# A change to a kernel

A Trainium2 kernel in raw Bass for eight cores. Each change is traced through the code before it is run; then its result is given, and at the end why.

## The inputs

From the reference program:

~~~python
D_MODEL = 1024
BATCH = 1
SEQ = 256
DEPTH = 1
HEAD_DIM = 64
N_HEADS_DIL = 8
N_HEADS_SB = 8
D_DIL = N_HEADS_DIL * HEAD_DIM
D_SB = N_HEADS_SB * HEAD_DIM
D_MIX = D_DIL + D_SB
DIL_PATTERNS = ((128, 1), (512, 4), (2048, 16))
Q_BLOCK = 128
ROPE_THETA = 500000.0
ROPE_DIM = HEAD_DIM // 4
N_MEM = 256
MEM_HEADS = 4
MEM_HEAD_DIM = 128
D_MEM_ATTN = MEM_HEADS * MEM_HEAD_DIM
PEER_HEADS = 8
PEER_NKEYS = 128
PEER_N_EXPERTS = PEER_NKEYS * PEER_NKEYS
PEER_DKEY = 256
PEER_TOPK = 16
PEER_TOKEN_BLOCK = 128
EPS = 1e-6
POS_OFFSET_MAX = 1024
kernel_name = "hybrid_dilated_stickbreaking_peer_block"
_drawn_inputs = setup_inputs
def setup_inputs(seed: int = 0) -> dict:
    key = jax.random.key(seed)
    ks = jax.random.split(key, 24)
    f32 = jnp.float32
    def nrm(k, shape, scale):
        return jax.random.normal(k, shape, f32) * scale
    def gain(k, shape):
        return 1.0 + 0.02 * jax.random.normal(k, shape, f32)
    x = jax.random.normal(ks[0], (BATCH, SEQ, D_MODEL), f32)
    mem = jax.random.normal(ks[1], (BATCH, N_MEM, D_MODEL), f32)
    offset = jax.random.randint(ks[2], (BATCH, 1), 0, POS_OFFSET_MAX, dtype=jnp.int32)
    positions = (offset + jnp.arange(SEQ, dtype=jnp.int32)[None, :]).astype(jnp.int32)
    return {
        "x": x,
        "mem": mem,
        "positions": positions,
        "norm_mix_g": gain(ks[3], (DEPTH, D_MODEL)),
        "w_in": nrm(ks[4], (DEPTH, D_MODEL, 3 * D_MIX), D_MODEL ** -0.5),
        "qnorm_g_dil": gain(ks[5], (DEPTH, HEAD_DIM)),
        "knorm_g_dil": gain(ks[6], (DEPTH, HEAD_DIM)),
        "out_norm_g_dil": gain(ks[7], (DEPTH, D_DIL)),
        "out_norm_g_sb": gain(ks[8], (DEPTH, D_SB)),
        "w_out": nrm(ks[9], (DEPTH, D_MIX, D_MODEL), D_MIX ** -0.5),
        "norm_mem_g": gain(ks[10], (DEPTH, D_MODEL)),
        "norm_memtok_g": gain(ks[11], (DEPTH, D_MODEL)),
        "w_q_mem": nrm(ks[12], (DEPTH, D_MODEL, D_MEM_ATTN), D_MODEL ** -0.5),
        "w_kv_mem": nrm(ks[13], (DEPTH, D_MODEL, 2 * D_MEM_ATTN), D_MODEL ** -0.5),
        "qnorm_g_mem": gain(ks[14], (DEPTH, MEM_HEAD_DIM)),
        "knorm_g_mem": gain(ks[15], (DEPTH, MEM_HEAD_DIM)),
        "w_o_mem": nrm(ks[16], (DEPTH, D_MEM_ATTN, D_MODEL), D_MEM_ATTN ** -0.5),
        "norm_ffn_g": gain(ks[17], (DEPTH, D_MODEL)),
        "w_q_peer": nrm(ks[18], (DEPTH, D_MODEL, PEER_HEADS * PEER_DKEY), D_MODEL ** -0.5),
        "peer_sub_keys": nrm(ks[19], (DEPTH, PEER_HEADS, 2, PEER_NKEYS, PEER_DKEY // 2), (PEER_DKEY // 2) ** -0.5),
        "peer_u": nrm(ks[20], (DEPTH, PEER_N_EXPERTS, D_MODEL), D_MODEL ** -0.5),
        "peer_v": nrm(ks[21], (DEPTH, PEER_N_EXPERTS, D_MODEL), 0.25),
    }
def setup_inputs(seed=0):
    import zlib
    import numpy as np
    out = dict(_drawn_inputs(seed))
    spreads = {}
    factors = {'qnorm_g_dil': 4.009,
     'knorm_g_dil': 4.029,
     'out_norm_g_dil': 4.088,
     'out_norm_g_sb': 4.352,
     'norm_mem_g': 8.0,
     'norm_memtok_g': 8.0,
     'qnorm_g_mem': 8.0,
     'knorm_g_mem': 8.0,
     'norm_ffn_g': 30.22}
    for name, (base, spread) in spreads.items():
        noise = np.random.default_rng([zlib.crc32(name.encode()), seed]).standard_normal(out[name].shape)
        drawn = base * np.exp(spread * noise) if base else spread * noise
        out[name] = __import__('jax').numpy.asarray(drawn.astype(out[name].dtype))
    for name, factor in factors.items():
        out[name] = (out[name] * factor).astype(out[name].dtype)
    return out
~~~

## The kernel

This version passes the check below. Parts that the changes do not touch are left out, as marked.

~~~python
from contextlib import ExitStack
import numpy as np
import concourse.bass as bass
import concourse.mybir as mybir
F32 = mybir.dt.float32
F32R = mybir.dt.float32r
I32 = mybir.dt.int32
U32 = mybir.dt.uint32
ALU = mybir.AluOpType
ACT = mybir.ActivationFunctionType
AX = mybir.AxisListType.X
CORES = 8
P = 128
D = 1024
SEQ = 256
OWN = SEQ // CORES
REP = P // OWN
PARTS = 2 * OWN
NT = SEQ // P
KD = D // P
HD = 64
NH = 8
ROPE = HD // 4
HALF = ROPE // 2
MH, MHD = 4, 128
PH, TOPK = 8, 16
NKEY = 128
EPS = 1e-6
EARLY = [(0, 1, 0, 8), (1, 1, 0, 4), (2, 2, 0, 2), (4, 4, 0, 1)]
LATE = [(0, 1, 8, 8), (1, 1, 4, 4), (2, 2, 2, 3), (4, 4, 1, 2), (8, 8, 0, 1)]
NEARLY = sum(n * m for _, n, _, m in EARLY)
NCAND = NEARLY + sum(n * m for _, n, _, m in LATE)
assert all(any(a <= i < a + n and b <= j < b + m for a, n, b, m in EARLY + LATE)
           for i in range(TOPK) for j in range(TOPK) if (i + 1) * (j + 1) <= TOPK)
def placed(blocks, first):
    sizes = [n * m for _, n, _, m in blocks]
    return [(block, first + sum(sizes[:i])) for i, block in enumerate(blocks)]
EARLY, LATE = placed(EARLY, 0), placed(LATE, NEARLY)
WINDOWS, DILATIONS = (128, 512, 2048), (1, 4, 16)
LOWEST = -3.0e38
MASKED = -1.0e30
TWO_PI_PARTS = (6.28125, 0.0019340515136718750, float(2 * np.pi - 6.28125 - 0.0019340515136718750))
MAGIC = 1.5 * 2.0 ** 23
PI_SAFE = 3.1415925
(Q_B, K_B, K_A, Q_A, V_B, V_A, K_MEM, OUT0, OUT1, V_MEM, Q_MEM, O_MEM, PEER0, PEER1, PEER2, PEER3) = range(16)
ORDER = [(u, a) for u in (K_B, Q_B, K_A, Q_A) for a in range(2)]
ORDER += [(u, a) for u in (V_B, V_A, K_MEM) for a in range(2)]
ORDER += [(u, a) for a in (1, 0) for u in (OUT0, OUT1)]
ORDER += [(V_MEM, 0), (Q_MEM, 0), (Q_MEM, 1), (V_MEM, 1)]
ORDER += [(u, a) for u in (O_MEM, PEER0, PEER1, PEER2, PEER3) for a in range(2)]
PLACE = {half: n for n, half in enumerate(ORDER)}
NW = len(ORDER)
WHALF = 2048
WSLOTS = 6
HI_SLOTS = 5
SPLIT = range(NW - 2)
DVE_LO = [1, 3, 4, 7, 8, 17, 18, 21, 23, 25, 27, 29]
POOL_LO = [n for n in SPLIT if n not in DVE_LO]
COLS = 2 * TOPK
GROUP = 4
SPANS = [(j, j + GROUP) for j in range(0, COLS - GROUP, GROUP)] + [(j, j + 2) for j in range(COLS - GROUP, COLS, 2)]
SPAN_OF = {j: m for m, (first, last) in enumerate(SPANS) for j in range(first, last)}
GATHERS = [("u", j) for j in range(GROUP)]
for j in range(COLS):
    GATHERS += [("u", j + GROUP)] * (j + GROUP < COLS) + [("v", j)]
GATHERS[-14:] = [("u", 27), ("v", 23), ("u", 28), ("v", 24), ("v", 25), ("u", 29), ("v", 26), ("u", 30), ("v", 27),
                 ("v", 28), ("u", 31), ("v", 29), ("v", 30), ("v", 31)]
assert len(set(GATHERS)) == 2 * COLS
PICKED = [0, 1, 2] + list(range(GROUP, COLS + 1, GROUP))
BETWEEN = 1
GATHER_AT = {what: n for n, what in enumerate(GATHERS)}
FIRST_SLOTS = 8
GSLOTS = FIRST_SLOTS + WSLOTS * 2
CONST = {}
_at = 0
for _name, _n in (("same_token", OWN), ("taps", SEQ),
                  ("untapped", SEQ), ("earlier", NT * OWN), ("not_earlier", NT * OWN), ("later", NT * SEQ),
                  ("iota_cand", NCAND)):
    CONST[_name] = slice(_at, _at + _n)
    _at += _n
NCONST = _at
class Signal:
    def __init__(self, sem):
        self.sem, self.n = sem, 0
    def on(self, ins):
        ins.then_inc(self.sem, 1)
        self.n += 1
        return self.n
def hybrid_layer(nc, x, mem, pos, weights, keys, ffn_gain_row, cols, head_gains, consts, u_rows, v_rows, out):
    with ExitStack() as ctx:
        def sb(name, shape, dt=F32):
            return ctx.enter_context(nc.sbuf_tensor(name, shape, dt))
        def sem(name):
            return ctx.enter_context(nc.semaphore(name))
        def room_twice(name, width, parts):
            typed, end = [], 0
            with ExitStack() as room:
                for part, first, n in parts:
                    if first > end:
                        room.enter_context(nc.sbuf_tensor(f"before_{part}", [P, first - end], F32))
                    typed.append(room.enter_context(nc.sbuf_tensor(part, [P, n], F32R)))
                    end = first + n
            return sb(name, [P, width]), typed
        X0 = WSLOTS * WHALF
        room, (*ring_lo, x_hi, x_lo, m_hi, m_lo) = room_twice(
            "room", X0 + 4 * KD * SEQ,
            [(f"ring_lo{s}", s * WHALF, WHALF) for s in range(WSLOTS)]
            + [(name, X0 + i * KD * SEQ, KD * SEQ) for i, name in enumerate(("x_hi", "x_lo", "m_hi", "m_lo"))])
        ring = [room[:, s * WHALF:(s + 1) * WHALF] for s in range(WSLOTS)]
        x_hi, x_lo, m_hi, m_lo = (part[:].rearrange("p (k t) -> p k t", k=KD) for part in (x_hi, x_lo, m_hi, m_lo))
        gathered = [room[:, (X0 + s * D if s < FIRST_SLOTS else (s - FIRST_SLOTS) * D):][:, 0:D] for s in range(GSLOTS)]
        w_hi = [sb(f"w_hi{s}", [P, WHALF], F32R) for s in range(HI_SLOTS)]
        own = sb("own", [P, KD, 2, OWN], F32R)
        own_mem = sb("own_mem", [P, MH, 2, OWN], F32R)
# ... lines 115 to 126 left out
        def constant(name):
            return const[:, CONST[name]]
# ... lines 129 to 133 left out
        later_r = sb("later_r", [P, NT * SEQ], F32R)
        iota_cand = constant("iota_cand")
        eps = sb("eps", [P, 1])
        gain = sb("gain", [P, 2 + 5 * KD + HALF + P])
# ... lines 138 to 155 left out
        PAIR = P + 2 * OWN
        BLOCK = P + OWN
# ... lines 158 to 164 left out
        def places():
            at_ = [0]
            def take(*shape):
                n = int(np.prod(shape))
                at_[0] += n
                assert at_[0] <= stage.shape[1], at_[0]
                part = stage[:, at_[0] - n:at_[0]]
                names = [f"d{i}" for i in range(len(shape))]
                return part.rearrange(f"p ({' '.join(names)}) -> p {' '.join(names)}", **dict(zip(names, shape)))
            return take
        take = places()
# ... lines 176 to 183 left out
        scores = take(2, 2, NKEY)
        top_val, top_id = take(2, 2, TOPK), take(2, 2, TOPK)
        top_pos = take(2, 2, TOPK).bitcast(U32)
        cand_val, cand_id = take(2, NCAND), take(2, NCAND)
        best, best_at = take(2, TOPK), take(2, TOPK)
        best_pos = take(2, TOPK).bitcast(U32)
        qp_pad = take(2, 2, 4, BLOCK)
        expert, gate = take(2, TOPK), take(2, TOPK)
        match = junk[:, 0:TOPK * NCAND].rearrange("p (k c) -> p k c", k=TOPK)
        expert_i = sb("expert_i", [P, 2, TOPK], I32)
        dots = sb("dots", [P, COLS])
        acts = sb("acts", [P, COLS])
        spread = k_memt.rearrange("p c t -> p (c t)").rearrange("p (j t) -> p j t", t=OWN)
        ps = ctx.enter_context(nc.psum_tensor("ps", [P, 8, 512], F32))
        def bank(b, n=1):
            return ps[:, b:b + n, :].rearrange("p b n -> p (b n)")
# ... lines 200 to 243 left out
        cand_grid_ready = sem("cand_grid_ready")
        experts_ready, best_centred, gates_exp = sem("experts_ready"), sem("best_centred"), sem("gates_exp")
        gather_done = [sem(f"gather_done{s}") for s in range(GSLOTS)]
        dots_done, gelu_done, spread_ready, v_used = (
            sem("dots_done"), sem("gelu_done"), sem("spread_ready"), sem("v_used"))
        out_ready, stored = sem("out_ready"), sem("stored")
        dve_step, act_step, pool_step = sem("dve_step"), sem("act_step"), sem("pool_step")
        block = ctx.enter_context(nc.Block())
        def hi_of(n):
            return w_hi[n % HI_SLOTS][:].rearrange("p (k n) -> p k n", k=4)
        def lo_of(n):
            return ring_lo[n % WSLOTS][:].rearrange("p (k n) -> p k n", k=4)
        def raw_of(n):
            return ring[n % WSLOTS].rearrange("p (k n) -> p k n", k=4)
        def w_done(u, a=1):
            return PLACE[u, a] + 1
        def pair_sums(engine, dst, src, pairs, at_):
            a, n, b, m = pairs
            return engine.tensor_tensor(dst[:, at_:at_ + n * m].rearrange("p (a b) -> p a b", a=n),
                                        src[:, 0, a:a + n].unsqueeze(2).broadcast_to([P, n, m]),
                                        src[:, 1, b:b + m].unsqueeze(1).broadcast_to([P, n, m]), ALU.add)
        def group_out(b, par):
            rows = slice(par * HD, (par + 1) * HD)
            return ps[rows, b, 0:8 * OWN].rearrange("p (c q t) -> p c q t", c=4, q=2)[:, :, par, :]
        PART_OF = {Q_B: 0, Q_A: 1, OUT0: 0, OUT1: 1, Q_MEM: 0, PEER0: 0, PEER1: 1, PEER2: 0, PEER3: 1}
        BANK_OF = {Q_B: 4, Q_A: 4, OUT0: 0, OUT1: 3, Q_MEM: 0, PEER0: 6, PEER1: 7, PEER2: 1, PEER3: 2}
        STICK_BANK = {OUT0: 4, OUT1: 5}
        @block.sync
        def _(sp):
            def load_weights(first, last):
                for n in range(first, last):
                    if n >= WSLOTS:
                        sp.wait_ge(w_used, n - WSLOTS + 1)
                    sp.dma_start(ring[n % WSLOTS], weights[n]).then_inc(w_loaded[n % WSLOTS], 16)
# ... lines 278 to 299 left out
        def _(pool):
            step = Signal(pool_step)
            def chain(ins):
                pool.wait_ge(pool_step, step.on(ins))
            pool.memset(eps[:], EPS).then_inc(eps_ready, 1)
            pool.memset(ones[:], 1.0).then_inc(pads_ready, 1)
# ... lines 306 to 320 left out
            for pairs, at_ in EARLY:
                if pairs[1] > 1 and pairs[3] > 1:
                    pair_sums(pool, cand_id[:, 0], top_id[:, 0], pairs, at_).then_inc(cand_grid_ready, 1)
            for n, (table, j) in enumerate(GATHERS):
                if table == "u" and j in PICKED:
                    pool.wait_ge(experts_ready, PICKED.index(j) + 1)
                if n == FIRST_SLOTS:
                    pool.wait_ge(w_used, NW)
# ... lines 329 to 331 left out
                pool.indirect_dma_start(
                    out=gathered[n % GSLOTS], out_offset=None, in_=(u_rows if table == "u" else v_rows),
                    in_offset=bass.IndirectOffsetOnAxis(ap=expert_i[:, j // TOPK, j % TOPK:j % TOPK + 1].bitcast(U32), axis=0),
                ).then_inc(gather_done[n % GSLOTS], 16)
        @block.tensor
        def _(pe):
            def parts_ready(n):
                if n in DVE_LO:
                    pe.wait_ge(dve_lo_ready, DVE_LO.index(n) + 1)
                else:
                    pe.wait_ge(pool_lo_ready, POOL_LO.index(n) + 1)
            def project_rows(u, a, b, parts, tiles=(0, 1)):
                n = PLACE[u, a]
                hi, lo = parts
                parts_ready(n)
                for t in tiles:
                    for k in range(4):
                        for m, (x_, w) in enumerate(((hi, hi_of(n)), (hi, lo_of(n)), (lo, hi_of(n)))):
                            ins = pe.matmul(bank(b + t), x_[:, 4 * a + k, t * P:(t + 1) * P], w[:, k, :],
                                            start=(a == 0 and k == 0 and m == 0), stop=(a == 1 and k == 3 and m == 2))
                if tiles[-1] == NT - 1:
                    ins.then_inc(w_used, 1)
                return ins
            def project_cols(u, a, b):
                n = PLACE[u, a]
                for m, (w, x_) in enumerate(((hi_of(n), x_hi), (hi_of(n), x_lo), (lo_of(n), x_hi))):
# ... lines 358 to 364 left out
                    for c in range(4):
                        for k in range(4):
                            ins = pe.matmul(ps[:, b + c // 2, (c % 2) * SEQ:][:, 0:SEQ],
                                            w[:, k, c * P:(c + 1) * P], x_[:, 4 * a + k, :],
                                            start=(a == 0 and c % 2 == 0 and k == 0 and m == 0),
                                            stop=(a == 1 and k == 3 and m == 2), skip_group_check=True)
                ins.then_inc(w_used, 1)
            def project_own(u, a, b, first, last):
                n = PLACE[u, a]
                parts_ready(n)
                for k in range(4):
                    for m, w in enumerate((hi_of(n), lo_of(n))):
                        ins = pe.matmul(ps[0:PARTS, b, :], own[:, 4 * a + k].rearrange("p w t -> p (w t)"), w[:, k, :],
                                        start=(first and k == 0 and m == 0), stop=(last and k == 3 and m == 1))
                ins.then_inc(w_used, 1)
            def project_own_unit(u):
                for a in range(2):
                    project_own(u, a, BANK_OF[u], a == 0, a == 1)
            def project_own_as_is(u, a):
                n, b = PLACE[u, a], BANK_OF[u]
                pe.wait_ge(w_loaded[n % WSLOTS], 16 * (n // WSLOTS + 1))
                for k in range(4):
                    ins = pe.matmul(ps[0:OWN, b, :], turned[:, 4 * a + k, :], raw_of(n)[:, k, :],
                                    start=(a == 0 and k == 0), stop=(a == 1 and k == 3))
                ins.then_inc(w_used, 1)
            def join_rows(part, b):
                return pe.matmul(bank(b), sum_parts, part, start=True, stop=True)
            def join_turned(part, out_):
                return pe.matmul(out_, part, sum_parts[:, 0:OWN], start=True, stop=True)
            def turn_sums(parts_, b, taken_):
                for k in range(KD):
                    if k % 4 == 0:
                        pe.wait_ge(taken_[k // 4], 1)
                    ins = join_turned(parts_[:, k // 4, (k % 4) * P:][:, 0:P], ps[:, b + k // 4, k % 4 * OWN:][:, 0:OWN])
                    if k % 4 == 3:
                        ins.then_inc(own_turned, 1)
            def sums_of_squares(n, b):
                pe.wait_ge(squares_joined, n)
                pe.matmul(ps[0:PARTS, b, 0:1], square_sums, ones[:], start=True, stop=True).then_inc(o_summed, 1)
            def turn_rows(src, t, b, done):
                for k in range(KD):
                    ins = pe.transpose(ps[:, b + k // 4, (k % 4) * P:][:, 0:P], src[:, t, k * P:(k + 1) * P], ident[:])
                    if k % 4 == 3:
                        ins.then_inc(done, 1)
            def keep_warm(n, b):
                for _ in range(n):
                    pe.matmul(ps[:, b, 0:P], ident[:], ident[:], start=True, stop=True)
# ... lines 412 to 435 left out
            for a in range(NT):
                for c in range(4):
                    ins = pe.matmul(ps[:, 0, a * SEQ + c * 2 * OWN:][:, 0:2 * OWN], k_bt[:, c, a * P:(a + 1) * P],
                                    qb_pad[:, c, :], start=(a == 0 and c == 0), stop=True, skip_group_check=True)
            ins.then_inc(b_scores, 1)
            project_own_unit(Q_A)
# ... lines 442 to 451 left out
            for a in range(NT):
                for s in range(NT):
                    for part in (soft_hi, soft_lo):
                        ins = pe.matmul(ps[:, 0, a * SEQ:(a + 1) * SEQ], later_r[:, s * SEQ + a * P:][:, 0:P],
                                        part[:, s * SEQ:(s + 1) * SEQ], start=False, stop=(s == 1 and part is soft_lo),
                                        skip_group_check=True)
            ins.then_inc(b_summed, 1)
# ... lines 459 to 562 left out
            for n in range(2):
                for a in range(2):
                    i = PLACE[O_MEM, a]
                    for k in range(2):
                        for m, w in enumerate((hi_of(i), lo_of(i))):
                            ins = pe.matmul(ps[0:PARTS, 2 + n, :], own_mem[:, 2 * a + k].rearrange("p w t -> p (w t)"),
                                            w[:, 2 * k + n, :], start=(a == 0 and k == 0 and m == 0),
                                            stop=(a == 1 and k == 1 and m == 1))
                    if n == 1:
# ... lines 572 to 577 left out
            def peer_queries(n):
                pe.wait_ge(taken[PEER0 + n], 1)
                if n >= 2:
                    pe.wait_ge(qp_ready, n - 1)
                for b in range(4):
                    out_ = ps[:, (4, 3)[n % 2], b * OWN:(b + 1) * OWN]
                    if n < 3:
                        ins = join_turned(parts_sb[:, n % 2, b * P:(b + 1) * P], out_)
                    else:
                        ins = pe.transpose(out_, parts_sb[0:OWN, 1, b * P:(b + 1) * P], ident[0:OWN, 0:OWN])
                ins.then_inc(qp_turned, 1)
            def peer_scores(half):
                for g in range(4):
                    pe.wait_ge(qp_ready, 2 * half + g // 2 + 1)
                    for w in range(2):
                        flat = qp_pad[:, half, w].rearrange("p g n -> p (g n)")
                        ins = pe.matmul(ps[:, half, w * NKEY:(w + 1) * NKEY], flat[:, g * P:(g + 1) * P],
                                        key_rows[:, (half * 4 + g) * 2 + w, :], start=(g == 0 and w == 0), stop=(g == 3),
                                        skip_group_check=True)
                ins.then_inc(key_scores, 1)
# ... lines 598 to 624 left out
        def _(act):
            step = Signal(act_step)
            def chain(ins):
                act.wait_ge(act_step, step.on(ins))
            def root(col, n, rows, done, scale=1.0, mean=None):
                mean = mean_of[0:rows, col:col + n] if mean is None else mean
                chain(act.activation(root_of[0:rows, col:col + n], mean, ACT.Ln, bias=eps[0:rows, :], scale=scale))
                act.activation(root_of[0:rows, col:col + n], root_of[0:rows, col:col + n], ACT.Exp,
                               scale=-0.5).then_inc(done, 1)
            def squares(src, col, width, done, scratch):
                rows = src.shape[0]
                chain(act.activation(scratch, src, ACT.Square, scale=float(width) ** -0.5,
                                     accum_out=mean_of[0:rows, col:col + 1]))
                root(col, 1, rows, done)
            def group_squares(b, at_):
                for par in range(2):
                    rows = slice(par * HD, (par + 1) * HD)
                    act.activation(squared[rows, at_:at_ + 4 * PARTS].rearrange("p (c r t) -> p c r t", c=4, r=2),
                                   group_out(b, par).unsqueeze(2).broadcast_to([HD, 4, 2, OWN]), ACT.Square,
                                   scale=(NH * HD) ** -0.5).then_inc(o_squared, 1)
            asked = [0]
            def root_of_sums(col, n, rows, width):
                asked[0] += 1
                act.wait_ge(sums_ready, asked[0])
                root(col, n, rows, roots_ready, 1.0 / width)
            def weights_hi(first, last):
                for n in range(first, last):
                    if n == 1:
                        act.wait_ge(w_hi_ready, 1)
                    act.wait_ge(w_loaded[n % WSLOTS], 16 * (n // WSLOTS + 1))
                    if n >= HI_SLOTS:
                        act.wait_ge(w_used, n - HI_SLOTS + 1)
                    act.activation(hi_of(n), raw_of(n), ACT.Copy).then_inc(w_hi_ready, 1)
            def turned_hi(dst, gains, a, t, b):
                for k in range(4):
                    ins = act.activation(dst[:, 4 * a + k, t * P:(t + 1) * P], ps[:, b, k * P:(k + 1) * P], ACT.Copy,
                                         scale=gains[:, 4 * a + k:4 * a + k + 1])
                return ins
            def mem_hi(t):
                for a in range(2):
                    act.wait_ge(m_turned, 2 * t + a + 1)
                    turned_hi(m_hi, mem_gain, a, t, 6 + a).then_inc(m_hi_ready, 1)
            def x_part_hi(a, t):
                act.wait_ge(x_turned, 2 * t + a + 1)
                turned_hi(x_hi, x_gain, a, t, 2 * t + a).then_inc(x_hi_ready, 1)
            def own_hi(first, last):
                act.activation(own[:, first:last, 0, :], turned[:, first:last], ACT.Copy).then_inc(own_hi_ready, 1)
            def take_part(u, scale=1.0):
                act.wait_ge(w_used, w_done(u))
                act.activation(parts_sb[:, PART_OF[u], :], ps[0:PARTS, BANK_OF[u], :], ACT.Copy, scale=scale).then_inc(taken[u], 1)
            def take_rows(u, dst, b):
                act.wait_ge(w_used, w_done(u))
                act.activation(dst.rearrange("p t n -> p (t n)"), bank(b, 2), ACT.Copy).then_inc(taken[u], 1)
# ... lines 678 to 703 left out
            for par in range(2):
                rows = slice(par * HD, (par + 1) * HD)
                act.activation(qb_pad[rows, :, par * OWN:(par + 1) * OWN],
                               ps[rows, 5, 0:4 * OWN].rearrange("p (c t) -> p c t", c=4), ACT.Copy,
# ... lines 708 to 737 left out
            for par in range(2):
                rows = slice(par * HD, (par + 1) * HD)
                act.activation(qa_pad[rows, :, :, par * OWN:(par + 1) * OWN],
                               ps[rows, 1, 0:4 * OWN].rearrange("p (g c t) -> p g c t", g=2, c=2),
# ... lines 742 to 773 left out
            act.activation(squared[:, 0:KD * PARTS].rearrange("p (k r t) -> p k r t", k=KD, r=2),
                           mixed.unsqueeze(2).broadcast_to([P, KD, 2, OWN]), ACT.Square,
                           scale=D ** -0.5).then_inc(h_squared, 1)
            root_of_sums(44, NT * MH, P, MHD)
# ... lines 778 to 792 left out
            act.activation(mprobs[:], ps[:, 4, 0:SEQ], ACT.Exp, bias=peak[:, 4:5], scale=root_of[:, 16:17],
                           accum_out=peak[:, 5:6]).then_inc(m_exp, 1)
            act.wait_ge(w_used, w_done(V_MEM))
            act.activation(v_mem[:, 1, :], bank(7), ACT.Copy).then_inc(taken[V_MEM], 1)
# ... lines 797 to 805 left out
            def take_queries(n):
                act.wait_ge(qp_turned, n + 1)
                act.wait_ge(pads_ready, 5)
                half = n // 2
                for w in range(2):
                    ins = act.activation(
                        qp_pad[:, half, w, 2 * (n % 2):2 * (n % 2) + 2, 0:OWN],
                        ps[:, (4, 3)[n % 2], 0:4 * OWN].rearrange(
                            "p (g w t) -> p g w t", g=2, w=2)[:, :, w, :], ACT.Copy)
                ins.then_inc(qp_ready, 1)
# ... lines 816 to 821 left out
            for late, blocks in enumerate((EARLY, LATE)):
                act.wait_ge(ids_ready, late + 1)
                for (a, n, b, m), at_ in blocks:
                    if not late and n > 1 and m > 1:
                        continue
                    sums = cand_id[:, 0, at_:at_ + n * m].rearrange("p (a b) -> p a b", a=n)
                    for i in range(min(n, m)):
                        if n <= m:
# ... lines 830 to 842 left out
            def gates(half):
                act.wait_ge(best_centred, half + 1)
                act.wait_ge(h_scaled, 2)
                act.activation(gate[:, half, :], gate[:, half, :], ACT.Exp, scale=root_of[:, 15:16],
                               accum_out=peak[:, 6 + half:7 + half]).then_inc(gates_exp, 1)
            def gelu(m):
                first, last = SPANS[m]
                act.wait_ge(dots_done, last)
                act.activation(acts[:, first:last], dots[:, first:last], ACT.Gelu).then_inc(gelu_done, 1)
            gates(0)
            for m in range(BETWEEN):
# ... lines 854 to 858 left out
        def _(dve):
            step = Signal(dve_step)
            def chain(ins):
                dve.wait_ge(dve_step, step.on(ins))
            def settle():
                dve.wait_ge(dve_step, step.n)
            def shifted_means(col, n, rows, scale=1.0):
                step.on(dve.tensor_scalar(shifted[0:rows, col:col + n], mean_of[0:rows, col:col + n], scale, EPS,
                                          ALU.mult, ALU.add))
            def newton(col, n, rows, done=None):
                a, y, t = (part[0:rows, col:col + n] for part in (shifted, root_of, newton_tmp))
                settle()
                chain(dve.scalar_tensor_tensor(t, a, -0.5, y, ALU.mult, ALU.mult))
                chain(dve.tensor_tensor(t, t, y, ALU.mult))
                ins = dve.scalar_tensor_tensor(y, t, 1.5, y, ALU.add, ALU.mult)
                if done is not None:
                    ins.then_inc(done, 1)
                else:
                    chain(ins)
            asked = [0]
            def inverse_root(col, n, rows, width):
                asked[0] += 1
                dve.wait_ge(sums_ready, asked[0])
                shifted_means(col, n, rows, 1.0 / width)
                dve.wait_ge(roots_ready, asked[0])
                newton(col, n, rows)
            def weights_lo(n):
                dve.wait_ge(w_hi_ready, SPLIT.index(n) + 1)
                dve.tensor_tensor(lo_of(n), raw_of(n), hi_of(n).bitcast(F32), ALU.subtract).then_inc(dve_lo_ready, 1)
            def turned_lo(hi, lo, gains, a, t, b):
                for k in range(4 * a, 4 * a + 4):
                    at_ = (slice(None), k, slice(t * P, (t + 1) * P))
                    ins = dve.scalar_tensor_tensor(lo[at_], ps[:, b, k % 4 * P:(k % 4 + 1) * P], gains[:, k:k + 1],
                                                   hi[at_].bitcast(F32), ALU.mult, ALU.subtract)
                return ins
            def mem_lo(t):
                for a in range(2):
                    dve.wait_ge(m_hi_ready, 2 * t + a + 1)
                    turned_lo(m_hi, m_lo, mem_gain, a, t, 6 + a).then_inc(m_lo_ready, 1)
            def x_part_lo(a, t):
                dve.wait_ge(x_hi_ready, NT * a + t + 1)
                turned_lo(x_hi, x_lo, x_gain, a, t, 2 * t + a).then_inc(x_lo_ready, 1)
            def own_lo(n, first, last):
                dve.wait_ge(own_hi_ready, n)
                dve.tensor_tensor(own[:, first:last, 1, :], turned[:, first:last], own[:, first:last, 0, :].bitcast(F32),
                                  ALU.subtract).then_inc(own_ready, 1)
            def group_gained(b, first):
                for par in range(2):
                    rows = slice(par * HD, (par + 1) * HD)
                    dve.tensor_tensor(turned[rows, first:first + 4], group_out(b, par),
                                      mixed_gain[rows, first:first + 4].unsqueeze(2).broadcast_to([HD, 4, OWN]),
                                      ALU.mult).then_inc(o_gained, 1)
            def group_scale(n, col, b):
                dve.wait_ge(o_rooted, n)
                step.on(dve.tensor_scalar(shifted[0:PARTS, col:col + 1], ps[0:PARTS, b, 0:1], EPS, None, ALU.add))
                newton(col, 1, PARTS, o_scaled)
            def join_squares(first, blocks):
                src = squared[:, first:first + blocks * PARTS]
                dve.tensor_reduce(square_sums, src.rearrange("p (c q) -> p q c", c=blocks), AX,
                                  ALU.add).then_inc(squares_joined, 1)
            for t in range(NT):
                dve.wait_ge(x_rooted, t + 1)
# ... lines 921 to 934 left out
            for t in range(NT):
                step.on(dve.tensor_scalar(angle[:, 0, t * HALF:(t + 1) * HALF], freq, posf[:, t:t + 1], None, ALU.mult))
            settle()
            full, turns, rest = (angle[:, i, :] for i in range(3))
            for c in range(2):
                chain(dve.tensor_scalar(turns, full, float(1 / (2 * np.pi)), 0.25 * (1 - c), ALU.mult, ALU.add))
                chain(dve.tensor_scalar(turns, turns, MAGIC, None, ALU.add))
                chain(dve.tensor_scalar(turns, turns, MAGIC, None, ALU.subtract))
                chain(dve.scalar_tensor_tensor(rest, turns, -TWO_PI_PARTS[0], full, ALU.mult, ALU.add))
                chain(dve.scalar_tensor_tensor(rest, turns, -TWO_PI_PARTS[1], rest, ALU.mult, ALU.add))
                chain(dve.scalar_tensor_tensor(rest, turns, -TWO_PI_PARTS[2], rest, ALU.mult, ALU.add))
                chain(dve.tensor_scalar(rest, rest, float(np.pi / 2) * (1 - c), PI_SAFE, ALU.add, ALU.min))
                ins = dve.tensor_scalar(cossin[:, c].rearrange("p t f -> p (t f)"), rest, -PI_SAFE, None, ALU.max)
                if c:
                    ins.then_inc(angles, 1)
# ... lines 950 to 962 left out
            def norm_and_turn(rows, np_, tiles, w, col, ready):
# ... lines 964 to 967 left out
                chain(dve.tensor_tensor(sq, flat, flat, ALU.mult))
                dve.tensor_reduce(mean_of[0:np_, col:col + n], sq.rearrange("p (g d) -> p g d", d=HD), AX,
                                  ALU.add).then_inc(sums_ready, 1)
                inverse_root(col, n, np_, HD)
                chain(dve.tensor_tensor(heads, heads, root_of[0:np_, col:col + n].unsqueeze(2).broadcast_to([np_, n, HD]),
                                        ALU.mult))
                chain(dve.tensor_tensor(heads, heads, hgain[0:np_, w, :].unsqueeze(1).broadcast_to([np_, n, HD]), ALU.mult))
                four = [rope_tmp[0:np_, i, 0:n * HALF].rearrange("p (t h f) -> p t h f", h=NH, f=HALF) for i in range(4)]
                by_tile = rows.rearrange("p t (h d) -> p t h d", d=HD)
                for t in range(tiles):
                    x1, x2 = by_tile[:, t, :, 0:HALF], by_tile[:, t, :, HALF:ROPE]
                    cos, sin = (cossin[0:np_, c, t, :].unsqueeze(1).broadcast_to([np_, NH, HALF]) for c in range(2))
                    for i, (a, b) in enumerate(((x1, cos), (x2, sin), (x2, cos), (x1, sin))):
                        step.on(dve.tensor_tensor(four[i][:, t], a, b, ALU.mult))
                settle()
                x1, x2 = by_tile[:, :, :, 0:HALF], by_tile[:, :, :, HALF:ROPE]
                for t in range(tiles):
                    step.on(dve.tensor_tensor(x1[:, t], four[0][:, t], four[1][:, t], ALU.subtract))
                    ins = dve.tensor_tensor(x2[:, t], four[2][:, t], four[3][:, t], ALU.add)
                    if t < tiles - 1:
                        step.on(ins)
                settle()
                ins.then_inc(ready, 1)
            dve.wait_ge(loaded_const, 16)
            dve.wait_ge(b_log, 1)
            by_head = soft.rearrange("p (a h t) -> p a h t", a=NT, h=NH)
            chain(dve.scalar_tensor_tensor(soft, bank(0), 0.0, soft, ALU.max, ALU.add))
            dve.tensor_tensor(by_head, by_head, earlier.unsqueeze(2).broadcast_to([P, NT, NH, OWN]),
                              ALU.mult).then_inc(b_soft, 1)
            dve.wait_ge(b_soft_hi, 1)
# ... lines 998 to 1002 left out
            dve.tensor_tensor(stick.rearrange("p (a h t) -> p a h t", a=NT, h=NH),
                              bank(0).rearrange("p (a h t) -> p a h t", a=NT, h=NH),
                              not_earlier.unsqueeze(2).broadcast_to([P, NT, NH, OWN]), ALU.add).then_inc(b_masked, 1)
            dve.wait_ge(qa_taken, 1)
            norm_and_turn(q_a.unsqueeze(1), OWN, 1, 0, 36, qa_normed)
            mem_lo(1)
            dve.wait_ge(a_scores, 1)
            for g in range(2):
                chain(dve.tensor_tensor(probs[:, g, :], ps[:, 1, g * SEQ:(g + 1) * SEQ], untapped, ALU.add))
                chain(dve.tensor_reduce(peak[:, g:g + 1], probs[:, g, :], AX, ALU.max))
                dve.tensor_scalar(peak[:, g:g + 1], peak[:, g:g + 1], -HD ** -0.5, None, ALU.mult).then_inc(a_max, 1)
            for g in range(2):
                dve.wait_ge(a_exp, g + 1)
                total = peak[:, 2 + g:3 + g]
                chain(dve.scalar_tensor_tensor(probs[:, g, :], probs[:, g, :], 1.0, taps, ALU.mult, ALU.mult,
                                               accum_out=total))
                chain(dve.reciprocal(total, total))
                dve.tensor_scalar(probs[:, g, :], probs[:, g, :], total, None, ALU.mult).then_inc(a_probs, 1)
# ... lines 1021 to 1035 left out
            for n, u in enumerate((OUT0, OUT1)):
                dve.wait_ge(behind_taken, n + 1)
                dve.wait_ge(w_used, PLACE[u, 0] + 1)
                dve.scalar_tensor_tensor(out_parts[:, n, :], ps[0:PARTS, BANK_OF[u], :], root_of[0:PARTS, 13:14], out_parts[:, n, :],
                                         ALU.mult, ALU.add).then_inc(taken[u], 1)
            dve.wait_ge(taken[K_MEM], 1)
            flat = k_mem.rearrange("p t n -> p (t n)")
            heads = k_mem.rearrange("p t (h d) -> p (t h) d", d=MHD)
            chain(dve.tensor_tensor(junk[:], flat, flat, ALU.mult))
            dve.tensor_reduce(mean_of[:, 44:44 + NT * MH], junk[:].rearrange("p (g d) -> p g d", d=MHD), AX,
                              ALU.add).then_inc(sums_ready, 1)
            def add_to_h():
                for n in range(2):
                    dve.wait_ge(out_joined, n + 1)
                    at_ = slice(n * 512, (n + 1) * 512)
                    dve.tensor_tensor(h[:, at_], h[:, at_], ps[:, 4 + n, :], ALU.add).then_inc(h_ready, 1)
            def gained(n, b, gains):
                for a in range(2):
                    four = slice(4 * a, 4 * a + 4)
                    dve.wait_ge(own_turned, 2 * (n - 1) + a + 1)
                    chain(dve.tensor_tensor(mixed[:, four], ps[:, b + a, 0:4 * OWN].rearrange("p (k t) -> p k t", k=4),
                                            h_turned[:, four], ALU.add))
                    dve.tensor_tensor(turned[:, four], mixed[:, four], gains[:, four].unsqueeze(2).broadcast_to([P, 4, OWN]),
                                      ALU.mult).then_inc(turned_ready, 1)
                    if n == 2:
# ... lines 1061 to 1067 left out
            inverse_root(44, NT * MH, P, MHD)
            dve.tensor_tensor(heads, heads, root_of[:, 44:44 + NT * MH].unsqueeze(2).broadcast_to([P, NT * MH, MHD]),
                              ALU.mult).then_inc(mk_normed, 1)
            dve.wait_ge(h_rooted, 1)
            step.on(dve.tensor_scalar(shifted[0:PARTS, 14:15], ps[0:PARTS, 3, 0:1], EPS, None, ALU.add))
            newton(14, 1, PARTS, h_scaled)
            weights_lo(21)
# ... lines 1075 to 1082 left out
            dve.wait_ge(mq_rooted, 1)
            step.on(dve.tensor_scalar(shifted[:, 16:17], ps[:, 3, 0:1], EPS, None, ALU.add))
            newton(16, 1, P)
            dve.wait_ge(m_scores, 1)
            chain(dve.tensor_reduce(peak[:, 4:5], ps[:, 4, 0:SEQ], AX, ALU.max))
            dve.scalar_tensor_tensor(peak[:, 4:5], peak[:, 4:5], -1.0, root_of[:, 16:17], ALU.mult,
                                     ALU.mult).then_inc(m_max, 1)
# ... lines 1090 to 1092 left out
            dve.wait_ge(m_probs_turned, 1)
            dve.tensor_copy(mprobs_t[:].rearrange("p s t -> p (s t)"), ps[:, 5, 0:SEQ]).then_inc(m_probs_t, 1)
            dve.wait_ge(m_out_hi, 1)
            dve.tensor_tensor(own_mem[:, :, 1, :], ps[:, 1, 0:MH * OWN].rearrange("p (c t) -> p c t", c=MH),
                              own_mem[:, :, 0, :].bitcast(F32), ALU.subtract).then_inc(m_out_ready, 1)
            weights_lo(25)
            dve.wait_ge(m_added, 1)
            dve.tensor_tensor(out_parts[:, 0, :], ps[0:PARTS, 2, :], out_parts[:, 0, :], ALU.add).then_inc(taken[O_MEM], 1)
            dve.wait_ge(w_used, w_done(O_MEM))
            dve.tensor_tensor(out_parts[:, 1, :], ps[0:PARTS, 3, :], out_parts[:, 1, :], ALU.add).then_inc(mem_added, 1)
            gained(2, 0, ffn_gain)
            weights_lo(27)
            weights_lo(29)
            def first_eight(rows, values, places):
                for row, val in zip(rows, values):
                    step.on(dve.max(val[:, 0:8], row))
                settle()
                for row, val, place in zip(rows, values, places):
                    step.on(dve.max_index(place[:, 0:8], val[:, 0:8], row))
                settle()
            def next_eight(rows, rest, values, places):
                for row, left, val in zip(rows, rest, values):
                    step.on(dve.match_replace(left, val[:, 0:8], row, LOWEST))
                settle()
                for row, val in zip(rest, values):
                    step.on(dve.max(val[:, 8:16], row))
                settle()
                for row, val, place in zip(rest, values, places):
                    step.on(dve.max_index(place[:, 8:16], val[:, 8:16], row))
                settle()
            def candidates(dst, src, blocks):
                for pairs, at_ in blocks:
                    step.on(pair_sums(dve, dst, src, pairs, at_))
            def number(half, eight):
                at_ = slice(8 * eight, 8 * eight + 8)
                chain(dve.tensor_copy(top_id[:, half, :, at_], top_pos[:, half, :, at_]))
                ins = dve.tensor_scalar(top_id[:, half, 0, at_], top_id[:, half, 0, at_], float(NKEY), None, ALU.mult)
                if half == 0:
                    ins.then_inc(ids_ready, 1)
                else:
                    chain(ins)
                    candidates(cand_id[:, half], top_id[:, half], (EARLY, LATE)[eight])
            def take_experts(half, eight):
                at_, n = slice(8 * eight, 8 * eight + 8), (NEARLY, NCAND)[eight]
                chain(dve.tensor_copy(best_at[:, half, at_], best_pos[:, half, at_]))
                for first, last in zip(PICKED, PICKED[1:]):
                    if first == 0 or (half, eight) != (first // TOPK, first % TOPK // 8):
                        continue
                    group = slice(first % TOPK, first % TOPK + last - first)
                    for k in range(group.start, group.stop):
                        step.on(dve.scalar_tensor_tensor(match[:, k, 0:n], iota_cand[:, 0:n], best_at[:, half, k:k + 1],
                                                         cand_id[:, half, 0:n], ALU.is_equal, ALU.mult,
                                                         accum_out=expert[:, half, k:k + 1]))
                    settle()
                    dve.tensor_copy(expert_i[:, half, group], expert[:, half, group]).then_inc(experts_ready, 1)
            def choose(half):
                dve.wait_ge(key_scores, half + 1)
                two = range(2)
                raw = [ps[:, half, w * NKEY:(w + 1) * NKEY] for w in two]
                rest = [scores[:, half, w, :] for w in two]
                lists = [top_val[:, half, w, :] for w in two], [top_pos[:, half, w, :] for w in two]
                sums, places = cand_val[:, half], [best_pos[:, half]]
                first_eight(raw, *lists)
                number(half, 0)
                if half == 0:
                    dve.wait_ge(ids_ready, 1)
                    chain(dve.tensor_tensor(expert[:, 0, 0:1], top_id[:, 0, 0, 0:1], top_id[:, 0, 1, 0:1], ALU.add))
                    dve.tensor_copy(expert_i[:, 0, 0:1], expert[:, 0, 0:1]).then_inc(experts_ready, 1)
                candidates(sums, top_val[:, half], EARLY)
                settle()
                first_eight([sums[:, 0:NEARLY]], [best[:, half]], places)
                if half == 0:
                    dve.wait_ge(cand_id_ready, 3)
                    dve.wait_ge(cand_grid_ready, 1)
                take_experts(half, 0)
                next_eight(raw, rest, *lists)
                number(half, 1)
                candidates(sums, top_val[:, half], LATE)
                settle()
                next_eight([sums], [sums], [best[:, half]], places)
                if half == 0:
                    dve.wait_ge(cand_id_ready, 10)
                take_experts(half, 1)
                dve.tensor_scalar(gate[:, half], best[:, half], best[:, half, 0:1], None,
                                  ALU.subtract).then_inc(best_centred, 1)
            def finish_gates(half):
                dve.wait_ge(gates_exp, half + 1)
                chain(dve.reciprocal(peak[:, 6 + half:7 + half], peak[:, 6 + half:7 + half]))
                chain(dve.tensor_scalar(gate[:, half], gate[:, half], peak[:, 6 + half:7 + half], None, ALU.mult))
            def dot_group(m):
                for j in range(*SPANS[m]):
                    n = GATHER_AT["u", j]
                    dve.wait_ge(gather_done[n % GSLOTS], 16 * (n // GSLOTS + 1))
                    dve.scalar_tensor_tensor(gathered[n % GSLOTS], gathered[n % GSLOTS], 1.0, x_rep, ALU.mult, ALU.mult,
                                             accum_out=dots[:, j:j + 1]).then_inc(dots_done, 1)
            def weigh_group(m):
                at_ = slice(*SPANS[m])
                n = at_.stop - at_.start
                dve.wait_ge(gelu_done, m + 1)
                chain(dve.tensor_tensor(acts[:, at_], acts[:, at_],
                                        gate.rearrange("p h k -> p (h k)")[:, at_], ALU.mult))
                dve.tensor_tensor(spread[:, at_, :], same_token.unsqueeze(1).broadcast_to([P, n, OWN]),
                                  acts[:, at_].unsqueeze(2).broadcast_to([P, n, OWN]),
                                  ALU.mult).then_inc(spread_ready, 1)
            choose(0)
# ... lines 1198 to 1211 left out
            for m in range(BETWEEN, len(SPANS)):
                dot_group(m)
                weigh_group(m)
            for n, (summed, count) in enumerate(((half_summed, 1), (v_used, COLS))):
                dve.wait_ge(summed, count)
                at_ = slice(n * 512, (n + 1) * 512)
                dve.tensor_tensor(out_rows[:, at_], h[0:OWN, at_], ps[0:OWN, 5 + n, :], ALU.add).then_inc(out_ready, 1)
def core_constants(core):
    c = np.zeros((P, NCONST), np.float32)
# ... lines 1221 to 1223 left out
    back = token[p % OWN][:, None] - token[None, :]
    taps = sum(((back >= 0) & (back <= w) & (back % d == 0)).astype(np.float32) for w, d in zip(WINDOWS, DILATIONS))
    c[:, CONST["taps"]] = taps
    c[:, CONST["untapped"]] = np.where(taps == 0, MASKED, 0)
    key = token.reshape(NT, P).T[:, :, None]
    before = (key < token[:OWN]).reshape(P, NT * OWN)
    c[:, CONST["earlier"]] = before
    c[:, CONST["not_earlier"]] = np.where(before, 0, MASKED)
    c[:, CONST["later"]] = -(key >= token).astype(np.float32).reshape(P, NT * SEQ)
    c[:, CONST["iota_cand"]] = np.arange(NCAND)
    return c
def kernel(x, mem, positions, norm_mix_g, w_in, qnorm_g_dil, knorm_g_dil, out_norm_g_dil, out_norm_g_sb, w_out,
# ... lines 1236 to 1239 left out
    def blocks(w, n):
        k, c = w.shape[0] // P, w.shape[1] // n
        return w.reshape(k, P, n, c).transpose(2, 1, 0, 3)
    w_in, w_kv = np.asarray(w_in)[0], np.asarray(w_kv_mem)[0]
    units = dict(zip((Q_A, K_A, V_A, Q_B, K_B, V_B), blocks(w_in, 6)))
    units.update(zip((K_MEM, V_MEM), blocks(w_kv, 2)))
    units.update(zip((OUT0, OUT1), blocks(np.asarray(w_out)[0], 2)))
    units[Q_MEM] = blocks(np.asarray(w_q_mem)[0], 1)[0]
    units[O_MEM] = blocks(np.asarray(w_o_mem)[0], 1)[0]
    units.update(zip((PEER0, PEER1, PEER2, PEER3), blocks(np.asarray(w_q_peer)[0], 4)))
    weights = np.stack([np.split(units[u], 2, axis=1)[a].reshape(P, WHALF) for u, a in ORDER])
    keys = np.ascontiguousarray(np.asarray(peer_sub_keys)[0].reshape(2 * PH, NKEY, P).transpose(2, 0, 1)).reshape(P, WHALF)
    mixed_g = np.concatenate([np.asarray(out_norm_g_dil)[0], np.asarray(out_norm_g_sb)[0]])
    freq = np.float32(500000.0) ** (-np.arange(0, ROPE, 2, dtype=np.float32) / np.float32(ROPE))
    cols = np.concatenate([np.asarray(qnorm_g_mem).T, np.asarray(knorm_g_mem).T,
                           np.asarray(norm_mem_g)[0].reshape(KD, P).T, np.asarray(norm_ffn_g)[0].reshape(KD, P).T,
                           mixed_g.reshape(KD, P).T, np.asarray(norm_mix_g)[0].reshape(KD, P).T,
                           np.asarray(norm_memtok_g)[0].reshape(KD, P).T,
                           np.broadcast_to(freq, (P, HALF)),
                           (np.arange(P)[:, None] % OWN == np.arange(P) % OWN).astype(np.float32)], axis=1)
    head_gains = np.concatenate([np.asarray(qnorm_g_dil), np.asarray(knorm_g_dil)], axis=0)
# ... lines 1261 to 1269 left out
    ap = {n: nc.dram_tensor(n, a.shape, mybir.dt.from_np(a.dtype), kind="ExternalInput").ap()
          for n, a in in_maps[0].items()}
    out = nc.dram_tensor("out", (OWN, D), F32, kind="ExternalOutput").ap()
    hybrid_layer(nc, out=out, **ap)
    r = run_bass_kernel_spmd(nc, in_maps, core_ids=list(range(CORES)))
    return np.concatenate([r.results[c]["out"] for c in range(CORES)], axis=0).reshape(1, SEQ, D)
~~~

## The check

Each version is built for the chip and then run in the instruction-level simulator with its race detector on. The run must end, and the outputs must be finite and agree with the reference within bounds. A version can fail by a data race, a semaphore race, a deadlock, NaN or inf, wrong values, a read of memory that it has not written, or a refusal by the build. The simulator fills memory that was never written with NaN and refuses most reads of bytes that still belong to an earlier tile. The race detector takes semaphore waits and drains, with what follows from them, as order. Queue order serves between TensorE's matmuls and transposes, except in the row-tile case below; on another engine it does not order a compute instruction's write after an earlier compute instruction's read, whatever the distance. It also counts as data races, when nothing orders them, two engines on one PSUM bank and 32-partition quadrant, reads included; two matmuls from different row tiles of one tiling mode into one bank and quadrant; and two Pool instructions in which different Q7 cores both read or both write the same 16 partitions, the cores being counted from each operand's start partition. A wait on an engine's compute instruction covers its earlier compute instructions. Most reads of SBUF or PSUM bytes last written under another tensor's name are refused, padding included.

## Change 1, to the kernel above

~~~diff
--- before.py
+++ after.py
@@ -66,7 +66,7 @@
 GATHERS[-14:] = [("u", 27), ("v", 23), ("u", 28), ("v", 24), ("v", 25), ("u", 29), ("v", 26), ("u", 30), ("v", 27),
                  ("v", 28), ("u", 31), ("v", 29), ("v", 30), ("v", 31)]
 assert len(set(GATHERS)) == 2 * COLS
-PICKED = [0, 1, 2] + list(range(GROUP, COLS + 1, GROUP))
+PICKED = [0, 1] + list(range(TOPK // 2, COLS + 1, TOPK // 2))
 BETWEEN = 1
 GATHER_AT = {what: n for n, what in enumerate(GATHERS)}
 FIRST_SLOTS = 8
@@ -1135,16 +1135,12 @@
             def take_experts(half, eight):
                 at_, n = slice(8 * eight, 8 * eight + 8), (NEARLY, NCAND)[eight]
                 chain(dve.tensor_copy(best_at[:, half, at_], best_pos[:, half, at_]))
-                for first, last in zip(PICKED, PICKED[1:]):
-                    if first == 0 or (half, eight) != (first // TOPK, first % TOPK // 8):
-                        continue
-                    group = slice(first % TOPK, first % TOPK + last - first)
-                    for k in range(group.start, group.stop):
-                        step.on(dve.scalar_tensor_tensor(match[:, k, 0:n], iota_cand[:, 0:n], best_at[:, half, k:k + 1],
-                                                         cand_id[:, half, 0:n], ALU.is_equal, ALU.mult,
-                                                         accum_out=expert[:, half, k:k + 1]))
-                    settle()
-                    dve.tensor_copy(expert_i[:, half, group], expert[:, half, group]).then_inc(experts_ready, 1)
+                hit = match[:, 0:8, 0:n]
+                chain(dve.tensor_tensor(hit, iota_cand[:, 0:n].unsqueeze(1).broadcast_to([P, 8, n]),
+                                        best_at[:, half, at_].unsqueeze(2).broadcast_to([P, 8, n]), ALU.is_equal))
+                chain(dve.tensor_tensor(hit, hit, cand_id[:, half, 0:n].unsqueeze(1).broadcast_to([P, 8, n]), ALU.mult))
+                chain(dve.tensor_reduce(expert[:, half, at_], hit, AX, ALU.add))
+                dve.tensor_copy(expert_i[:, half, at_], expert[:, half, at_]).then_inc(experts_ready, 1)
             def choose(half):
                 dve.wait_ge(key_scores, half + 1)
                 two = range(2)
~~~

### Trace

1. The diff, hunk by hunk.
 - `PICKED` goes from `[0, 1, 2, 4, 8, 12, ..., 32]` to `[0, 1, 8, 16, 24, 32]`. It is used by Pool's `experts_ready` waits and, formerly, by the loop in `take_experts`.
 - `take_experts` loses its per-group loop of `scalar_tensor_tensor` with `accum_out`, including the skip `if first == 0 ...: continue`. It gains four chained or counted DVE instructions over eight rows: `is_equal`, `mult`, `tensor_reduce` and `tensor_copy`. These touch `match` (in `junk`), `best_at`, `cand_id`, `expert`, `expert_i`, `dve_step` and `experts_ready`.

2. The count of `experts_ready` comes first.
 - DVE increments: `choose(0)` once after `dve.tensor_copy(expert_i[:, 0, 0:1], expert[:, 0, 0:1])` gives 1. `take_experts(0, 0)` gives 2, `(0, 1)` gives 3, `(1, 0)` gives 4 and `(1, 1)` gives 5.
 - Pool waits `PICKED.index(j) + 1`: j=0 waits 1, j=1 waits 2, j=8 waits 3, j=16 waits 4 and j=24 waits 5. The index 32 is never a column.
 - Value 2 covers columns 0 to 7, 3 covers 8 to 15, 4 covers 16 to 23 and 5 covers 24 to 31. Each "u" gather therefore sees its column written.
 - A "v" gather of column j stands after "u" of j in `GATHERS`, the rewritten tail included (v 31 is last, u 31 three entries earlier). Only DVE increments the semaphore, so the counts agree with no deadlock.

3. Shapes and sizes.
 - EARLY sums to 8+4+4+4 = 20 = `NEARLY`. LATE sums to 8+4+6+8+8 = 34, so `NCAND` = 54. `match` is `[P, 16, 54]` over 864 columns of `junk`.
 - `hit` is `[P, 8, 20]` for eight 0 and `[P, 8, 54]` for eight 1, inside `match`.
 - `iota_cand[:, 0:n].unsqueeze(1)` broadcasts to `[P, 8, n]`; `best_at[:, half, at_].unsqueeze(2)` gives `[P, 8, n]`; `cand_id` does likewise. `tensor_reduce` along the innermost axis gives `[P, 8]`, matching `expert[:, half, at_]`.
 - All operands are SBUF on DVE starting at the same partition, so no quadrant mismatch arises. Partition reach is through dim 0 only, and the reduction runs along the free dimension, as VectorE requires.

4. Are the values the same? For each of eight winners the row holds 1.0 where iota equals the position and 0 elsewhere. Multiplying by the id and adding leaves the id, at most 16383, exact in fp32. `cand_id[:, half, 0:n]` is fully written for n: for half 0 the waits `cand_id_ready` 3 and 10 and `cand_grid_ready` 1 remain in `choose`, and for half 1 `number` writes it on DVE, with `settle()` later. Column 0 also gets the largest sum's id, which is the sum of the first ids of both lists. No value fault shows.

5. DVE ordering inside the new block.
 - `best_at` is chained before the `is_equal`; each of `is_equal`, `mult` and `tensor_reduce` is chained, and `tensor_copy` follows the reduce's wait. The in-place `hit` multiply waits for its producer.
 - Rows 0 to 7 of `hit` are rewritten by the next call. Its earlier reader, the reduce, was waited on.
 - For `expert[:, 0, 0:1]`, the first copy reads it in `choose(0)`, and the reduce writes it after many `settle()` waits on later DVE instructions, which cover that copy. These close on `chain` and `settle`.

6. Does the removed skip matter? The old loop refused `first == 0`, so column 0 of half 0 was never written in `take_experts`. The new call with half 0, eight 0 has `at_ = slice(0, 8)`, and its last line is `dve.tensor_copy(expert_i[:, half, at_], expert[:, half, at_]).then_inc(experts_ready, 1)`. It therefore writes `expert_i[:, 0, 0:1]` a second time.
 Who reads that column? Pool, at n = 0, waits `experts_ready` >= 1, then issues `pool.indirect_dma_start(... ap=expert_i[:, j // TOPK, j % TOPK:j % TOPK + 1] ...)` with j = 0. The value 1 is already given by the early copy in `choose(0)`, so this read may occur from that moment on.

7. Does something make DVE's second write wait for that read?
 - Between the first and second writes of column 0, DVE passes: `candidates`, `settle`, `first_eight`, `cand_id_ready` >= 3, `cand_grid_ready` >= 1, and the chains of `take_experts`.
 - `cand_grid_ready` is incremented by Pool's `pair_sums` in the EARLY loop, which is printed before the `for n, (table, j) in enumerate(GATHERS)` loop. It says nothing about gather 0, which comes later on Pool.
 - `cand_id_ready` counts the other half-0 id work. Its count of 3 belongs to EARLY blocks with n or m equal to 1, which the ACT loop fills after `ids_ready`. Some of the ACT lines (830 to 842) are left out, but the printed part waits only on `ids_ready` and has no tie to a gather.
 - `dve_step` counts DVE alone.
 - The gather's completion is `gather_done[0]` reaching 16, and DVE's printed wait for it is in `dot_group(0)`, reached only after `choose(0)` has run `take_experts(0, 0)`.
 No printed line orders the read before the write.

8. Could the reader be ordered the other way, after the second write? Pool would need `experts_ready` >= 2 before gather 0, but `PICKED.index(0) + 1` is 1. The wait for 2 comes at j = 1, n = 1, after gather 0 has been issued. The lines 329 to 331 left out of Pool's loop could add a Pool wait, but a Pool wait for 2 at n = 0 would undo the purpose of index 0, and the printed wait asks only 1.

9. Would identical bytes excuse it? Step 4 finds the same id written, so the output would be right on any timing. The race check concerns accesses and order, not values, and a write by DVE against a read by Pool's indirect DMA is a pair on different agents. The Trainium skill states that engines run in parallel and are ordered only through semaphores, so unsynchronised access to the same memory is a hazard. This one stays open.

10. Remaining places, briefly. Columns 1 to 7 are written once, before their gathers' wait for 2. Columns 8 to 31 are written once each. The final `experts_ready` total is 5, and `gather_done` indices are untouched. `match` row 0 is now written earlier, in `junk[:, 0:54]`; the old code first wrote row 1 at that moment. Readers of `junk` in left-out lines are not visible, but the printed K_MEM users read the whole width, on DVE.

11. Weighing. The count, shapes, values and DVE chains hold. The single fault is the second write of `expert_i[:, 0, 0:1]` while gather u0's offset read is unordered with it. It needs no special schedule to be unordered, and it comes before any output is stored. The forecast is a data race on `expert_i` between the DVE copy and Pool's first gather.

Verdict before the run: it fails with a data race (chance of passing: 6 in 100).

### Result

The version failed with a data race.

~~~text
RaceCondition: Single-core race (core 0)
WRITE(expert_i) without proper synchronization with prior op READ(expert_i) that updates gather_done0 to 16, but this WRITE only waited on gather_done0 >= 0.
Prior Instruction I-185 :  PL DMACopy out=[dt.float32@room_set+12288:[[20480, 128], [1, 1024]]] in=[dt.float32@u_rows_set:[[1024, 16384], [1, 1024]], dt.uint32@expert_i_set:[[32, 128], [1, 1]], R[Pool_last_index_183]] queue=qPoolDynamic mode=Copy oob_is_err=True cce_op=AluOpType.bypass single_packet=False ant_dge_precooked=False  update:S[gather_done0]+=16
Current Instruction I-2064 : DVE TensorCopy wait:S[dve_step]>=109 out=[dt.int32@expert_i_set:[[32, 128], [1, 8]]] in=[dt.float32@stage_set+5624:[[6144, 128], [1, 8]]]  update:S[experts_ready]++1
~~~

## Trying a fix

Steps 6 to 9 already found this fault. I-185 is Pool's first gather, which reads column 0 of `expert_i` and adds 16 to `gather_done0`; I-2064 is the eight-column DVE copy in `take_experts(0, 0)`, ordered behind `gather_done0` only at 0. The repair must leave column 0 to the early copy.

~~~diff
--- before.py
+++ after.py
@@ -1141,5 +1141,6 @@
                 chain(dve.tensor_tensor(hit, hit, cand_id[:, half, 0:n].unsqueeze(1).broadcast_to([P, 8, n]), ALU.mult))
                 chain(dve.tensor_reduce(expert[:, half, at_], hit, AX, ALU.add))
-                dve.tensor_copy(expert_i[:, half, at_], expert[:, half, at_]).then_inc(experts_ready, 1)
+                fresh = slice(max(at_.start, 1 - half), at_.stop)
+                dve.tensor_copy(expert_i[:, half, fresh], expert[:, half, fresh]).then_inc(experts_ready, 1)
             def choose(half):
                 dve.wait_ge(key_scores, half + 1)
~~~

For half 0 and eight 0 `fresh` is columns 1 to 7; the other three calls keep all eight, so each column of `expert_i` is written once, before the count that its gather awaits. The five increments of `experts_ready` stay. The reduce still writes `expert` column 0, read earlier only by a DVE copy that later waits cover. The remaining risk is an unprinted user of `junk`, whose first columns are now written sooner; it looks small. Chance of passing: 91 in 100.

The patched version passed the check.

The pass confirms that leaving column 0 out of the wide copy removes the race, and that the merged search, its five counts and the earlier use of `junk` pass the check; it was not run on a chip. The patch cures the fault and adds no order. It gives up only the uniform eight-column copy; the reduce still computes column 0. A DVE wait for 16 on `gather_done[0]` before the copy could also serve, at the price of holding DVE there, so the repair did not have to leave column 0 to the early copy, as the try said.

## Why change 1 failed

A write needs an order after an earlier read of the same bytes by another engine's DMA, whatever value it writes: the check's rule, and the Trainium skill's overview on concurrent access without a semaphore. Before the change, `if first == 0 or ...: continue` kept column 0 to its one early write.

By the code, the second write should put the same id there: position 0 is the sum of both lists' largest values, and its id is the sum of both first ids. A chip's gather would then fetch the same row either way, so only the checker objects, barring a rounding tie resolved to another position (not run).

The trace in hindsight. The forecast was right. Steps 6 and 7 decided it.

Step 10 is false in "`match` row 0 is now written earlier, in `junk[:, 0:54]`": at that moment n is `NEARLY` = 20, so row 0 covers `junk[:, 0:20]`; 54 columns are written only by the calls with eight = 1. This does not touch the outcome.

Step 7 left `cand_id_ready` partly to unseen ACT lines, and step 8 left open the unseen Pool lines. The failing result settles both: the detector found no order from the gather's read to the write. Step 9's equal values were not tested there, since that run stopped at the race. The patched version, which passed, writes column 0 only once, so it does not test them either.

To carry over. When per-group writes are merged into one wider write, check whether the loop skipped an element that was published early. A second write of it must be ordered after the early read has completed, directly or through other waits, or else the read must be ordered after that write, even when the value is the same.
